# A change to a kernel

A Trainium2 kernel in raw Bass. Each change is traced through the code before it is run; then its result is given, and at the end why.

## The inputs

From the reference program:

~~~python
D_MODEL = 1024
BATCH = 1
SEQ = 256
DEPTH = 2
GDN_HEADS = 4
GDN_DK = 128
GDN_DV = 128
CONV_WIDTH = 4
GDN_CHUNK = 64
ATT_HEADS = 4
ATT_DH = 128
IDX_HEADS = 4
IDX_DH = 64
TOPK_MAX = 256
Q_BLOCK = 128
GLA_HEADS = 4
GLA_DK = D_MODEL // 2 // GLA_HEADS
GLA_DV = D_MODEL // GLA_HEADS
GLA_RANK = 16
GLA_TAU = 16.0
GLA_CHUNK = 64
N_GROUPS = 4
EXPERTS_PER_GROUP = 8
N_EXPERTS = N_GROUPS * EXPERTS_PER_GROUP
TOP_K_EXPERTS = 2
D_EXPERT = 512
MOE_BLOCK = 128
ROPE_THETA = 10000.0
EPS = 1e-6
GDN_QK = GDN_HEADS * GDN_DK
GDN_V = GDN_HEADS * GDN_DV
ATT_W = ATT_HEADS * ATT_DH
EVEN_SPLITS = [GDN_QK, GDN_QK, GDN_V, GDN_V, GDN_HEADS, GDN_HEADS,
               ATT_W, ATT_W, ATT_W, IDX_HEADS * IDX_DH, IDX_DH, IDX_HEADS]
EVEN_IN = int(sum(EVEN_SPLITS))
EVEN_MIX = GDN_V + ATT_W
ODD_SPLITS = [GLA_HEADS * GLA_DK, GLA_HEADS * GLA_DK, GLA_HEADS * GLA_DV,
              GLA_HEADS * GLA_DV, GLA_RANK]
ODD_IN = int(sum(ODD_SPLITS))
ODD_MIX = GLA_HEADS * GLA_DV
def setup_inputs(seed=0):
    out = dict(first_inputs(seed))
    for name, value in second_inputs(seed + 1).items():
        if name != "x":
            out[name + "_2"] = value
    return out
def setup_inputs(seed=0):
    import zlib
    import numpy as np
    out = dict(_drawn_inputs(seed))
    spreads = {}
    factors = {'norm_mix': 3.481,
     'norm_ffn': 2.97,
     'gdn_dt_bias': 8.0,
     'gdn_out_norm': 7.42,
     'gla_b_gate2': 4.635,
     'gla_out_norm': 8.0,
     'router_group_b': 8.0,
     'router_exp_b': 6.865,
     'hawk_norm_2': 6.181,
     'hawk_gate_a_b_2': 8.0,
     'hawk_gate_x_b_2': 8.0,
     'hawk_mem_norm_2': 8.0,
     'nsa_norm_2': 8.0,
     'nsa_pe_k_2': 8.0,
     'nsa_pe_v_2': 12.903,
     'nsa_mem_norm_2': 8.0,
     'final_norm_2': 7.961}
    for name, (base, spread) in spreads.items():
        noise = np.random.default_rng([zlib.crc32(name.encode()), seed]).standard_normal(out[name].shape)
        drawn = base * np.exp(spread * noise) if base else spread * noise
        out[name] = jnp.asarray(drawn.astype(out[name].dtype))
    for name, factor in factors.items():
        out[name] = (out[name] * factor).astype(out[name].dtype)
    return out
~~~

## The kernel

This version passes the check below. Parts that the changes do not touch are left out, as marked.

~~~python
from contextlib import ExitStack
import numpy as np
import concourse.bass as bass
from concourse import mybir
F32 = mybir.dt.float32
I32 = mybir.dt.int32
U32 = mybir.dt.uint32
ALU = mybir.AluOpType
ACT = mybir.ActivationFunctionType
AX = mybir.AxisListType
P = 128
T = 256
TT = T // P
D = 1024
KD = D // P
# ... lines 16 to 45 left out
C_IDENT = 0
# ... lines 47 to 65 left out
def constants():
# ... lines 67 to 76 left out
    for t in range(TT):
# ... lines 78 to 82 left out
        for n, ok in enumerate(kinds):
# ... lines 84 to 103 left out
    for at, dim in ((C_INV, 128), (C_INV + 64, IDX_DH)):
# ... lines 105 to 108 left out
        self.sem, self.n, self.start = sem, 0, 0
    def up(self, k=1):
        self.n += k
        return self.sem
    def at(self, k):
        return self.start + k
# ... lines 115 to 129 left out
for _name, _rows in (("norm_mix", 16), ("hawk_norm_2", 8), ("nsa_norm_2", 8), ("hawk_mem_norm_2", 8),
                     ("nsa_mem_norm_2", 8), ("hawk_conv_b_2", 8), ("hawk_gate_a_b_2", 8), ("hawk_gate_x_b_2", 8),
                     ("hawk_lambda_2", 8), ("gla_b_gate2", 4)):
    COL_A[_name] = (sum(n for _, n in COL_A.values()), _rows)
ROWS_A = sum(n for _, n in COL_A.values())
COL_B = {}
for _name, _rows in (("gdn_conv_w", 48), ("hawk_conv_w_2", 32), ("nsa_pe_k_2", 16), ("nsa_pe_v_2", 16)):
    COL_B[_name] = (sum(n for _, n in COL_B.values()), _rows)
ROWS_B = sum(n for _, n in COL_B.values())
# ... lines 139 to 141 left out
def program(nc, A, consts, dists, out, last_stage=None):
    with ExitStack() as ctx, ExitStack() as end:
        names = {}
        def sb(stack, name, shape, dt=F32):
            names[name] = names.get(name, 0) + 1
            return stack.enter_context(nc.sbuf_tensor(name if names[name] == 1 else f"{name}_{names[name]}", shape, dt))
        def sem(name):
            return ctx.enter_context(nc.semaphore(name))
# ... lines 150 to 156 left out
        ada_bias = sb(ctx, "ada_bias", [P, 2, 4, KD])
# ... lines 158 to 160 left out
        bank = [ctx.enter_context(nc.psum_tensor(f"bank{i}", [P, 512], F32)) for i in range(8)]
        expert_out = nc.dram_tensor("expert_out", (EXPERTS * CAP, D), F32, kind="Internal").ap()
        gate_rows = nc.dram_tensor("gate_rows", (2, EXPERTS, T), F32, kind="Internal").ap()
        ident = kc[:, C_IDENT:C_IDENT + P]
# ... lines 165 to 180 left out
        vector_steps = Signal(sem("vector_steps"))
# ... lines 182 to 185 left out
        def cols_of(w, k0, nk, parts):
            width = sum(n for _, n in parts)
            dmas, at = [], 0
            for c0, n in parts:
# ... lines 190 to 193 left out
        first = {}
        def group(name):
            first[name] = len(chunks)
# ... lines 197 to 218 left out
        for layer in range(2):
            if layer == 0:
# ... lines 221 to 224 left out
                for n, parts in enumerate([[(c0, 512)] for c0 in (0, 512, 1024, 1536, 2056, 2568, 3080)] + [[(2048, 8), (3592, 324)]]):
                    even_at.append(len(chunks))
                    cols_of(w, 0, KD, parts)
# ... lines 228 to 239 left out
            else:
                for n, j in enumerate((6, 0, 1, 4, 5, 2, 3)):
# ... lines 242 to 270 left out
            cols_of(A[name][0], 0, 16, [(0, PHI)])
        group("nsa_out")
        for half in range(2):
            cols_of(A["nsa_w_out_2"][0], 0, 8, [(512 * half, 512)])
            cols_of(A["nsa_w_out_2"][0], 8, 2, [(512 * half, 512)])
        met = Signal(sem("stage_met"))
        whole = end.enter_context(nc.Block())
        landed_at = {}
        freed = {}
        issued = [0]
        def slot(c):
            nk, width, _ = chunks[c]
            return ring[:, c % RING, 0:nk * width].rearrange("p (k n) -> p k n", k=nk)
        def whole_slot(c):
            return ring[:, c % RING, :]
        def load_chunk(sp, c):
            for at, n, src in chunks[c][2]:
                dst = whole_slot(c) if at is None else slot(c)[:, :, at:at + n]
                sp.dma_start(dst, src).then_inc(landed[c % RING].up(16), 16)
            landed_at[c] = landed[c % RING].n
        for c in range(len(chunks)):
            before = landed_at.get(c - RING, 0)
            landed_at[c] = before + 16 * len(chunks[c][2])
        def fill_ring(sp, last):
            while issued[0] < min(len(chunks), last + 1 + RING):
                c = issued[0]
                if c >= RING:
                    s, n = freed[c - RING]
                    sp.wait_ge(s, n)
                load_chunk(sp, c)
                issued[0] += 1
        def arrived(pe, c):
            pe.wait_ge(landed[c % RING].sem, landed_at[c])
        def frees(c0, n):
            for j in range(n):
                freed[c0 + j] = (chunk_used.sem, chunk_used.n + j + 1)
        signals = {}
        def signal(name):
            s = signals.setdefault(name, None) or Signal(sem(name))
            signals[name] = s
            s.start = s.n
            return s
        memory_kv = sb(ctx, "gates0", [P, 2, D])
        st_first = ctx.enter_context(ExitStack())
        router_w = sb(st_first, "router_w", [P, 2, KD, GROUPS + EXPERTS])
        router_b = sb(st_first, "router_b", [1, 2, GROUPS + EXPERTS])
        router_in, bias_in = signal("router_in"), signal("ada_bias_in")
        consts_in, tables_in = signal("consts_in"), signal("tables_in")
        spare_in = [signal(f"spare{n}_landed") for n in range(2)]
        gates = [memory_kv, sb(st_first, "gates1", [P, 2, D])]
        mod = [sb(st_first, f"mod{layer}", [P, 4, KD]) for layer in range(2)]
        cond = sb(st_first, "cond", [P, KD, 32])
        memory_kT = {name: memory_kv[:, n, 0:512].rearrange("p (m t) -> p m t", m=2) for n, name in enumerate(("hawk", "nsa"))}
        memory_v = {name: memory_kv[:, n, 512:].rearrange("p (t d) -> p t d", t=TT) for n, name in enumerate(("hawk", "nsa"))}
        def turn_tiles(pe, src, per_bank):
            for b in range(4):
                for k in (2 * b, 2 * b + 1):
                    for t in range(TT):
                        at = (k % 2) * T + t * P
                        last = nc.tensor.transpose(bank[b][:, at:at + P], src[:, t, k * P:(k + 1) * P], ident)
                last.then_inc(per_bank.up(), 1)
        def keep_warm(dst, n):
            for _ in range(n):
                nc.tensor.matmul(dst[:, 0:C_EARLY - 1], ident, kc[:, 0:C_EARLY - 1], start=True, stop=True)
        def condition_products(c, dst, cond, bias=None):
            for k in range(KD):
                g = k % 4
                if k == 4 and bias is not None:
                    nc.tensor.matmul(dst[0:32, :], ident[:, 0:32], bias, start=False, stop=False)
                last = nc.tensor.matmul(dst[32 * g:32 * g + 32, :], cond[:, k, :], slot(c)[:, k, :], start=(k < 4), stop=(4 <= k))
            return last
        def condition_rows(c, q, dsts, cond):
            for j in range(4):
                for n in range(2):
                    g = 2 * ((j + q) % 2) + n
                    last = nc.tensor.matmul(dsts[j][32 * g:32 * g + 32, :], cond[:, 2 * q + n, :], slot(c)[:, n, 512 * j:512 * (j + 1)],
                                            start=(q < 2), stop=(2 <= q))
            return last
        def sum_row_parts(dst, parts, which=range(4)):
            for j in which:
# ... lines 351 to 356 stand in the diff
            with ExitStack() as st:
# ... lines 358 to 363 stand in the diff
                squares, root = signal("mean_square_ready"), signal("root_ready")
                normed, turned, squared, inverse = signal("normed"), signal("tiles_turned"), signal("heads_squared"), signal("norm_inverse_ready")
                used0 = chunk_used.n
                other_parts = {}
                with Stage(whole, met) as block:
                    @block.sync
                    def _(sp):
                        sp.dma_start(kc[:, 0:C_EARLY], consts[:, 0:C_EARLY]).then_inc(consts_in.up(16), 16)
                        for c in range(4):
                            load_chunk(sp, c)
                        sp.dma_start(kc[:, C_EARLY:], consts[:, C_EARLY:]).then_inc(consts_in.up(16), 16)
                        for c in range(4, RING):
                            load_chunk(sp, c)
                        issued[0] = RING
                        fill_ring(sp, c0 + 3)
                    @block.scalar
                    def _(act):
                        act.dma_start(silu_c[:, :], flat(A["c"]).rearrange("(k p) -> p k", p=P)).then_inc(c_in.up(16), 16)
                        act.dma_start(x[:, :, :], A["x"][0].rearrange("(t p) d -> p t d", p=P)).then_inc(x_in.up(16), 16)
                        act.dma_start(first_gain[:, :], A["norm_mix"][0].rearrange("(k p) -> p k", p=P)).then_inc(bias_in.up(16), 16)
                        act.dma_start(ada_bias[:, 0, 0:2, :], A["ada_b"][0, 0:2 * D].rearrange("(q k p) -> p q k", p=P, k=KD)).then_inc(bias_in.up(16), 16)
                        act.wait_ge(c_in.sem, c_in.at(16))
                        nc.scalar.activation(silu_c[:, :], silu_c[:, :], ACT.Silu).then_inc(silu_ready.up(), 1)
                        act.wait_ge(x_in.sem, x_in.at(16))
                        nc.scalar.activation(xn[:, 1, :], x[:, 1, :], ACT.Square, accum_out=stat[:, 0, 1:2]).then_inc(squared.up(), 1)
                        act.wait_ge(squares.sem, squares.at(1))
                        nc.scalar.activation(stat[:, 2, :], stat[:, 1, :], ACT.Sqrt).then_inc(root.up(), 1)
                        act.wait_ge(inverse.sem, inverse.at(1))
                        nc.scalar.activation(xn[:, 1, :], x[:, 1, :], ACT.Identity, scale=stat[:, 0, 1:2]).then_inc(normed.up(), 1)
                        for stage_rows, table in ((rowsB, COL_B), (rowsA, COL_A)):
                            for name, (at, n) in table.items():
                                act.dma_start(stage_rows[at:at + n, :], flat(A[name]).rearrange("(r p) -> r p", p=P)).then_inc(tables_in.up(16), 16)
                        act.wait_ge(chunk_used.sem, used0 + 4)
                        for j in (0, 1):
                            nc.scalar.copy(parts[:, j, :], bank[4 + j][:, :]).then_inc(parts_copied.up(), 1)
                        act.wait_ge(mod_ready.sem, mod_ready.at(1))
                        for k in (2, 3, 6, 7):
                            nc.scalar.activation(hT[:, k, :], bank[k // 2][:, (k % 2) * T:(k % 2 + 1) * T], ACT.Identity, bias=mod[0][:, 1, k:k + 1],
                                                 scale=mod[0][:, 0, k:k + 1])
                    @block.vector
                    def _(dve):
                        dve.wait_ge(silu_ready.sem, silu_ready.at(1))
                        nc.vector.tensor_copy(cond[:, :, :], silu_c[:, :].unsqueeze(2).to_broadcast([P, KD, 32])).then_inc(cond_ready.up(), 1)
                        dve.wait_ge(x_in.sem, x_in.at(16))
                        nc.vector.tensor_tensor_reduce(xn[:, 0, :], x[:, 0, :], x[:, 0, :], 1.0, 0.0, ALU.mult,
                                                       ALU.add, stat[:, 0, 0:1]).then_inc(vector_steps.up(), 1)
                        dve.wait_ge(vector_steps.sem, vector_steps.n)
                        dve.wait_ge(squared.sem, squared.at(1))
                        nc.vector.tensor_scalar(stat[:, 1, :], stat[:, 0, :], 1.0 / D, EPS, ALU.mult, ALU.add).then_inc(squares.up(), 1)
                        dve.wait_ge(root.sem, root.at(1))
                        nc.vector.reciprocal(stat[:, 0, :], stat[:, 2, :]).then_inc(inverse.up(), 1)
                        dve.wait_ge(inverse.sem, inverse.n)
                        nc.vector.tensor_scalar(xn[:, 0, :], x[:, 0, :], stat[:, 0, 0:1], None, ALU.mult).then_inc(normed.up(), 1)
                        dve.wait_ge(chunk_used.sem, used0 + 4)
# ... lines 418 to 427 stand in the diff
                        dve.wait_ge(turned.sem, turned.at(4))
                        for k in (0, 1, 4, 5):
                            nc.vector.tensor_scalar(hT[:, k, :], bank[k // 2][:, (k % 2) * T:(k % 2 + 1) * T], mod[0][:, 0, k:k + 1],
                                                    mod[0][:, 1, k:k + 1], ALU.mult, ALU.add)
                    @block.tensor
                    def _(pe):
                        pe.wait_ge(cond_ready.sem, cond_ready.at(1))
                        for q in range(4):
                            if q == 3:
                                pe.wait_ge(consts_in.sem, consts_in.at(16))
                                pe.wait_ge(normed.sem, normed.at(TT))
                                turn_tiles(pe, xn, turned)
                            arrived(pe, c0 + q)
                            condition_rows(c0 + q, q, bank[4:8], cond).then_inc(chunk_used.up(), 1)
                            if q == 0:
                                pe.wait_ge(consts_in.sem, consts_in.at(16))
                            if q < 3:
# ... lines 445 to 455 stand in the diff
        def ada_products(dve, acc, n):
            c = vector_chunks[n][0]
            dst = acc[:, (n // 2) % 2, n % 2, :]
            if n >= 4:
                dve.wait_ge(ada_summed.sem, n // 2 - 1)
            arrived(dve, c)
            for k in range(KD):
                w, by = slot(c)[:, k, :], silu_c[:, k:k + 1]
                if k == 0:
                    ins = nc.vector.tensor_scalar(dst, w, by, None, ALU.mult)
                else:
                    ins = nc.vector.scalar_tensor_tensor(dst, w, by, dst, ALU.mult, ALU.add)
                if k < KD - 1:
                    ins.then_inc(vector_steps.up(), 1)
                    dve.wait_ge(vector_steps.sem, vector_steps.n)
            ins.then_inc(ada_taken.up(), 1)
        def ada_sum(pe, acc, n, banks):
            kind = vector_chunks[2 * n][2] // 2
            pe.wait_ge(ada_taken.sem, 2 * n + 2)
            if n:
                pe.wait_ge(ada_kept.sem, n)
            whole = acc[:, n % 2, :, :].rearrange("p h n -> p (h n)")
            for k in range(KD):
                if kind in (2, 5):
                    if k < 2:
                        last = nc.tensor.matmul(banks[k][:, :], ones, acc[:, n % 2, k, :], start=True, stop=True)
                elif kind < 2:
                    last = nc.tensor.matmul(banks[0][:, k:k + 1], whole[:, k * P:(k + 1) * P], ones[:, 0:1], start=True, stop=True)
                else:
                    for half in range(2):
                        last = nc.tensor.matmul(banks[0][half * 64:half * 64 + 64, k:k + 1], acc[:, n % 2, half, k::KD], ones[:, 0:1], start=True, stop=True)
            last.then_inc(ada_summed.up(), 1)
        def ada_keep(dve, n, banks):
            layer, kind = vector_chunks[2 * n][1], vector_chunks[2 * n][2] // 2
            dve.wait_ge(ada_summed.sem, n + 1)
            dve.wait_ge(bias_in.sem, bias_in.n)
            if kind in (2, 5):
                for h in range(2):
                    g = gates[layer][:, kind // 3, h * 512:(h + 1) * 512]
                    ins = nc.vector.tensor_tensor(g, banks[h][:, :], g, ALU.add)
                ins.then_inc(ada_kept.up(), 1)
                return
            half, shift = kind // 3, kind % 3 == 0
            row = mod[layer][:, 2 * half + (1 if shift else 0), :]
            ins = nc.vector.tensor_tensor(row, banks[0][:, 0:KD], ada_bias[:, layer, 2 * half + kind % 3, :], ALU.add)
            if not shift:
                ins.then_inc(vector_steps.up(), 1)
                dve.wait_ge(vector_steps.sem, vector_steps.n)
                gain = ffn_gain[:, layer, :] if half else col("norm_mix", 8 * layer, KD)
                ins = nc.vector.scalar_tensor_tensor(row, row, 1.0, gain, ALU.add, ALU.mult)
            ins.then_inc(ada_kept.up(), 1)
        def load_tables(act):
            for layer in range(2):
                for half in range(2):
                    act.dma_start(gates[layer][:, half, :], A["ada_b"][layer, (3 * half + 2) * D:(3 * half + 3) * D].partition_broadcast(P))\
                        .then_inc(bias_in.up(16), 16)
                act.dma_start(ada_bias[:, layer, 2:4, :], A["ada_b"][layer, 3 * D:5 * D].rearrange("(q p k) -> p q k", p=P, k=KD)).then_inc(bias_in.up(16), 16)
            act.dma_start(ada_bias[:, 1, 0:2, :], A["ada_b"][1, 0:2 * D].rearrange("(q k p) -> p q k", p=P, k=KD)).then_inc(bias_in.up(16), 16)
            act.dma_start(ffn_gain[:, :, :], A["norm_ffn"].rearrange("l (p k) -> p l k", k=KD)).then_inc(bias_in.up(16), 16)
        def load_routers(act):
            for layer in range(2):
                act.dma_start(router_w[:, layer, :, 0:GROUPS], A["router_group_w"][layer].rearrange("(p k) g -> p k g", p=P)).then_inc(router_in.up(16), 16)
                for g in range(GROUPS):
                    at = GROUPS + PER_GROUP * g
                    act.dma_start(router_w[:, layer, :, at:at + PER_GROUP], A["router_exp_w"][layer, g].rearrange("(p k) e -> p k e", p=P))\
                        .then_inc(router_in.up(16), 16)
            act.dma_start(router_b[:, :, 0:GROUPS], A["router_group_b"].unsqueeze(0)).then_inc(router_in.up(16), 16)
            act.dma_start(router_b[:, :, GROUPS:], A["router_exp_b"].rearrange("l g e -> l (g e)").unsqueeze(0)).then_inc(router_in.up(16), 16)
        def norm_stage(src, gain, shift, dst, load=None, xn=None):
            with ExitStack() as st:
                strided = xn is not None
                if xn is None:
                    xn = sb(st, "xn", [P, TT, D])
                def row(a, t, turned_k):
                    if not strided:
                        return a[:, t, :]
                    return a[:, t, :].rearrange("p (k q) -> p q k", k=KD) if turned_k else a[:, t, :].rearrange("p (q k) -> p q k", k=KD)
                stat = sb(st, "stat", [P, 3, TT])
                squares, root = signal("mean_square_ready"), signal("root_ready")
                normed, turned, squared, inverse = signal("normed"), signal("tiles_turned"), signal("heads_squared"), signal("norm_inverse_ready")
# ... lines 536 to 624 left out
        def project_stage(c0, plan, src, pairs=4, tensor_work=None, scalar_work=None, vector_work=None, at=None):
            at = at or [c0 + j for j in range(len(plan))]
            for j, c in enumerate(at):
# ... lines 628 to 632 left out
            with Stage(whole, met) as block:
# ... lines 634 to 637 left out
                def _(pe):
                    for j, (kind, _) in enumerate(plan):
# ... lines 640 to 646 left out
                def _(act):
                    for j, (_, evacuate) in enumerate(plan):
# ... lines 649 to 658 left out
        def to_tokens(dst, at=0, n=512, scale=1.0, src_at=0):
            return lambda pair: [(dst[:, t, at:at + n], pair[t][:, src_at:src_at + n], scale) for t in range(TT)]
        def to_channels(dst, m0, scale=1.0):
            return lambda pair: [(dst[:, m0 + 2 * b:m0 + 2 * b + 2, :], pair[b][:, :].rearrange("p (m t) -> p m t", m=2), scale)
                                 for b in range(2)]
        def out_stage(c0, parts, src, gate, after):
            n = 2 * len(parts)
# ... lines 666 to 668 left out
            last_k = parts[-1][0] + parts[-1][1] - 1
            with ExitStack() as st:
# ... lines 671 to 701 left out
                with Stage(whole, met) as block:
# ... lines 703 to 715 left out
                    def _(pe):
                        def out_part(t, half):
                            for i, (k0, nk) in enumerate(parts):
                                c = c0 + half * len(parts) + i
# ... lines 720 to 728 left out
                        def turn(t):
                            pe.wait_ge(normed.sem, normed.at(2 * t + 2))
                            for k in range(KD):
                                last = nc.tensor.transpose(turned_tile(t, k), xn[:, t, k * P:(k + 1) * P], ident)
# ... lines 733 to 747 left out
                        if not final:
                            if not more:
                                keep_warm(bank[0], 6)
# ... lines 751 to 754 left out
                    def _(dve):
                        def add(t, half):
                            if t < TT - 1:
                                dve.wait_ge(part_ready.sem, part_ready.at(half + 1))
                            else:
                                dve.wait_ge(chunk_used.sem, used0 + (half + 1) * len(parts))
# ... lines 761 to 848 left out
        def even_mixer(mixed, rowsA, rowsB, cond, acc):
            with ExitStack() as st:
# ... lines 851 to 856 left out
                with ExitStack() as st_att:
# ... lines 858 to 862 left out
                    with ExitStack() as st_raw:
# ... lines 864 to 885 left out
                        def turn_tables(pe):
                            pe.wait_ge(tables_in.sem, tables_in.n)
                            nc.tensor.transpose(bank[6][:, 0:ROWS_A], rowsA[:, :], ident[0:ROWS_A, 0:ROWS_A])
                            nc.tensor.transpose(bank[7][:, 0:ROWS_B], rowsB[:, :], ident[0:ROWS_B, 0:ROWS_B]).then_inc(tables_turned.up(), 1)
# ... lines 890 to 895 left out
                        def convolve_and_rotate(dve, evacuated):
# ... lines 897 to 912 left out
                            for n, (src, dst) in enumerate(((qb, qr), (kb, kr))):
# ... lines 914 to 988 left out
        def sparse_attention(mixed, qr, kr, ir, vb, small, qb, kb, cond, acc, conv, gdn_gates, rn, vec):
            scale = float(P) ** -0.5
            with ExitStack() as st:
# ... lines 992 to 999 left out
                with Stage(whole, met) as block:
# ... lines 1001 to 1005 left out
                    def _(dve):
                        nc.vector.tensor_copy(beta.rearrange("p (t h) -> p t h", t=TT), small[:, :, 0:H])
                        for n, (dst, m0, m, s) in enumerate(((qT, 0, 2, scale), (qT, 2, 2, scale), (kT, 0, 2, 1.0), (kT, 2, 2, 1.0),
# ... lines 1009 to 1013 left out
                    def _(pe):
                        tiles = [qr[:, :, h, :] for h in range(H)] + [kr[:, :, h, :] for h in range(H)]
                        tiles += [ir[:, :, 2 * m:2 * m + 2, :] for m in range(3)]
                        for n, tile in enumerate(tiles):
                            for t in range(TT):
                                at = (n % 2) * T + t * P
                                src = tile[:, t] if n < 8 else tile[:, t].rearrange("p h d -> p (h d)")
                                last = nc.tensor.transpose(bank[n // 2][:, at:at + P], src, ident)
# ... lines 1022 to 1025 left out
                c0 = first["ada_second"]
                frees(c0, 4)
                used0 = chunk_used.n
                parts = acc[:, :, :, :].rearrange("p a b n -> p (a b) n")
                rel_done, parts_copied, picked = signal("index_scores_taken"), signal("mod_parts_copied"), signal("mod_parts_summed")
# ... lines 1031 to 1039 left out
                with Stage(whole, met) as block:
# ... lines 1041 to 1044 left out
                    def _(pe):
# ... lines 1046 to 1062 left out
                        sum_row_parts(bank[0], parts).then_inc(picked.up(), 1)
# ... lines 1064 to 1068 left out
                        for t in range(TT):
                            pe.wait_ge(normal.sem, normal.at(t + 1))
                            for h in range(H):
                                for b in range(TT):
                                    at = ((h % 2) * TT + b) * P
                                    last = nc.tensor.transpose(bank[4 * t + h // 2][:, at:at + P], probs[:, t, h, b * P:(b + 1) * P], ident)
# ... lines 1075 to 1083 left out
                    def _(dve):
# ... lines 1085 to 1110 left out
                        dve.wait_ge(picked.sem, picked.at(1))
                        nc.vector.tensor_tensor(mod[1][:, 1, :], bank[0][:, 0:KD], ada_bias[:, 1, 0, :], ALU.add)
                        step(nc.vector.tensor_tensor(mod[1][:, 0, :], bank[0][:, KD:2 * KD], ada_bias[:, 1, 1, :], ALU.add))
                        nc.vector.scalar_tensor_tensor(mod[1][:, 0, :], mod[1][:, 0, :], 1.0, col("norm_mix", 8, KD), ALU.add, ALU.mult)
                        step(nc.vector.tensor_scalar(keep[:, :, :], score[:, :, :], TAKEN, -NEG, ALU.is_equal, ALU.mult))
                        step(nc.vector.scalar_tensor_tensor(keep[:, :, :], keep[:, :, :], NEG, causal, ALU.add, ALU.add))
                        for t in range(TT):
# ... lines 1118 to 1123 left out
                            nc.vector.tensor_reduce(stat[:, t, 0, :], probs[:, t, :, :], AX.X, ALU.max, negate=True).then_inc(shifted.up(), 1)
# ... lines 1125 to 1141 left out
                    def _(act):
# ... lines 1143 to 1152 left out
                        for j in range(4):
                            act.wait_ge(chunk_used.sem, used0 + j + 1)
                            nc.scalar.copy(parts[:, j, :], bank[(0, 1, 4, 5)[j]][:, :]).then_inc(parts_copied.up(), 1)
# ... lines 1156 to 1171 left out
        def delta_rule(mixed, conv, za, gates, rn):
            U = TT * H
            with ExitStack() as st:
# ... lines 1175 to 1179 left out
                with Stage(whole, met) as block:
# ... lines 1181 to 1188 left out
                    def _(pe):
                        for b in range(4):
                            for i in range(2 * TT):
                                j = 2 * TT * b + i
                                last = nc.tensor.matmul(bank[1 + b][:, i * P:(i + 1) * P], rn[:, 0, j:j + 1].to_broadcast([P, P]), ident,
# ... lines 1194 to 1199 left out
                with ExitStack() as st_d:
# ... lines 1201 to 1213 left out
                    with Stage(whole, met) as block:
# ... lines 1215 to 1236 left out
                        def _(dve):
# ... lines 1238 to 1259 left out
                            wideI = ident.unsqueeze(1).to_broadcast([P, U, P])
# ... lines 1261 to 1283 left out
                        def _(pe):
# ... lines 1285 to 1294 left out
                            for u in range(U):
                                last = nc.tensor.matmul(bank[(7, 0)[u // H]][:, (u % H) * P:(u % H + 1) * P], step[:, u, :], ident, start=True, stop=True)
                            last.then_inc(products.up(), 1)
                            pe.wait_ge(masked.sem, masked.at(1))
                            for u in range(U):
                                last = nc.tensor.transpose(bank[1 + u // H][:, (u % H) * P:(u % H + 1) * P], invT[:, u, :], ident)
# ... lines 1301 to 1323 left out
                with ExitStack() as st_o:
# ... lines 1325 to 1341 left out
                    with Stage(whole, met) as block:
                        @block.tensor
                        def _(pe):
                            for u in range(U):
                                nc.tensor.transpose(unit_cols(0, u), kT(u), ident)
                                vT = conv[:, 2 * H + u % H, (u // H) * P:(u // H + 1) * P]
                                last = nc.tensor.transpose(unit_cols(2, u), vT, ident)
# ... lines 1349 to 1370 left out
                            keep_warm(bank[6], 12)
# ... lines 1372 to 1420 left out
        def routing_stage(layer, st, gate_free, routes, parts, gate_halves, mem, plainT, first_sort):
# ... lines 1422 to 1440 left out
            parts_copied, picked = signal("mod_parts_copied"), signal("mod_parts_summed")
            mem_turned, mem_copied = signal("inputs_turned"), signal("inputs_copied")
            mem_banks = (1, 3, 7, 1)
            with Stage(whole, met) as block:
                @block.scalar
                def _(act):
# ... lines 1447 to 1449 left out
                    for j in range(len(gate_halves)):
                        nc.scalar.copy(parts[:, j, :], bank[part_banks[j]][:, :]).then_inc(parts_copied.up(), 1)
# ... lines 1452 to 1459 left out
                    def copy_gate(j):
                        act.wait_ge(picked.sem, picked.at(j + 1))
# ... lines 1462 to 1471 left out
                def _(pe):
# ... lines 1473 to 1479 left out
                    def turn_memory(b):
                        for k in (2 * b, 2 * b + 1):
                            for t in range(TT):
                                at = (k % 2) * T + t * P
                                last = nc.tensor.transpose(bank[mem_banks[b]][:, at:at + P], mem[:, t, k * P:(k + 1) * P], ident)
# ... lines 1485 to 1488 left out
                    def sum_gate(j):
                        pe.wait_ge(parts_copied.sem, parts_copied.at(j + 1))
                        nc.tensor.matmul(bank[part_banks[j]][:, :], pick.to_broadcast([P, P]), parts[:, j, :],
                                         start=True, stop=True).then_inc(picked.up(), 1)
# ... lines 1493 to 1510 left out
                    keep_warm(bank[4], 3)
                @block.vector
                def _(dve):
# ... lines 1514 to 1551 left out
                    nc.vector.tensor_reduce(mostf[:, :], bank[5][:, TT * EXPERTS:(TT + 1) * EXPERTS], AX.X, ALU.max)
# ... lines 1553 to 1580 left out
                    nc.vector.tensor_reduce(rowf[:, :, :], choice[:, :, 0:2, :], AX.X, ALU.add).then_inc(vector_steps.up(), 1)
# ... lines 1582 to 1588 left out
        def experts_stage(layer, gates, xn, gain, shift, parts, gate_halves, taken, mem, room, spare, final_row, final_row_in, next_gain, next_shift):
            c0 = first[f"experts{layer}"]
# ... lines 1591 to 1593 left out
            with ExitStack() as st:
# ... lines 1595 to 1622 left out
                with ExitStack() as st_r:
                    routing_stage(layer, st_r, hid_free, (gains, slots, row, most, spot, late_w, weight), parts, gate_halves, mem, plainT,
# ... lines 1625 to 1663 left out
                def chunk_of(e, part):
                    n = 3 * e + part
                    return c0 + n - sum(m < n for m in spare_parts[layer]) + sum(e >= 2 * pair for pair in bounds)
# ... lines 1667 to 1693 left out
                for n, pair in enumerate(bounds):
                    freed[first[f"{after_pair[pair]}_mem"]] = (chunk_used.sem, used0 + n + 1)
                chunk_used.n += len(bounds)
                values_ready, memory_kept, memory_scaled = signal("memory_values_ready"), signal("memory_kept"), signal("memory_scaled")
                def memory_products(pe, pair, value_bank, key_bank):
                    n, name = bounds.index(pair), after_pair[pair]
                    c = first[f"{name}_mem"]
# ... lines 1701 to 1776 left out
                with Stage(whole, met) as block:
# ... lines 1778 to 1809 left out
                    def _(pe):
                        fullest = pe.value_load(most[0:1, 0:1], min_val=0, max_val=T)
                        with pe.If(fullest <= CAP):
# ... lines 1813 to 1815 left out
                            def turn_tokens(e):
                                pe.wait_ge(rows_copied.sem, e + 1)
                                for c in range(KD // NQ):
                                    last = nc.tensor.transpose(bank[1][:, c * P:(c + 1) * P], own_rows[:, c * P:(c + 1) * P], ident)
# ... lines 1820 to 1838 left out
                            def two_experts(pair, i, peeled, closing=False):
                                for q in range(2):
# ... lines 1841 to 1860 left out
                                    if closing and q == 1:
                                        keep_warm(bank[3], 4)
                                    weights_in(pe, pair, i, q, 2)
                                    pe.wait_ge(hidT_ready.sem, e + 1)
                                    if closing and q == 0:
                                        pe.wait_ge(late_ready.sem, 1)
                                        for late_q in range(2):
                                            for t in range(TT):
                                                for h in range(NQ):
                                                    cols = slice(late_q * T + t * P, late_q * T + (t + 1) * P)
                                                    last = nc.tensor.matmul(bank[7][quarters[h], cols], late[:, late_q, t, :], ident, start=True, stop=True)
# ... lines 1872 to 1880 left out
                            keep_warm(bank[2], 2)
# ... lines 1882 to 1889 left out
                            keep_warm(bank[4], 4)
                            add_late(1)
                            keep_warm(bank[4], 14 if layer else 9)
                        with pe.Else():
                            for t in range(TT):
                                last = nc.tensor.transpose(bank[6][0:EXPERTS, t * P:(t + 1) * P], weight[:, t, 0, :], ident)
# ... lines 1896 to 2083 left out
        def gla_mixer(mixed):
# ... lines 2085 to 2090 left out
            with ExitStack() as st:
# ... lines 2092 to 2120 left out
                with Stage(whole, met) as block:
# ... lines 2122 to 2125 left out
                    def _(pe):
# ... lines 2127 to 2210 left out
                        keep_warm(bank[6], 15)
                    @block.scalar
                    def _(act):
# ... lines 2214 to 2229 left out
                        for i, (dst, scale) in enumerate(((qT, float(P) ** -0.5), (kT, 1.0))):
# ... lines 2231 to 2259 left out
                    def _(dve):
# ... lines 2261 to 2301 left out
                        for n in range(LEVELS + 1):
# ... lines 2303 to 2310 left out
                            if n == 1:
                                dve.wait_ge(scored.sem, scored.at(1))
                                keep_scores(ident, 4)
# ... lines 2314 to 2338 left out
        def attention_stage(units, depth=2):
            n = len(units)
            with ExitStack() as st:
# ... lines 2342 to 2351 left out
                def blocks(unit):
                    out = []
                    for s, (_, _, _, _, values) in enumerate(unit["segs"]):
# ... lines 2355 to 2359 left out
                with Stage(whole, met) as block:
                    @block.tensor
                    def _(pe):
                        for u in range(n + 3):
                            if u < n:
                                if u >= 2:
                                    pe.wait_ge(shifted.sem, shifted.at(u - 1))
                                for s, (q, k, nk, _, _) in enumerate(units[u]["segs"]):
                                    last = nc.tensor.matmul(score_bank(u, s)[:, 0:nk], q, k, start=True, stop=True)
                                last.then_inc(scored.up(), 1)
                            if u >= 3:
# ... lines 2371 to 2376 left out
                                for i, (s, k0, keys, v) in enumerate(bl):
# ... lines 2378 to 2380 left out
                            if 2 <= u < n + 2:
                                w = u - 2
                                pe.wait_ge(normal.sem, normal.at(w + 1))
                                for i, (s, k0, keys, _) in enumerate(blocks(units[w])):
                                    last = nc.tensor.transpose(bank[4 + i // 4][0:keys, (i % 4) * P:(i % 4 + 1) * P],
                                                               probs[:, w % 3, s, k0:k0 + keys], ident)
                                last.then_inc(turned.up(), 1)
                    @block.vector
                    def _(dve):
                        for u in range(n + 4):
                            if u < n:
                                dve.wait_ge(scored.sem, scored.at(u + 1))
                                for s, (_, _, nk, bias, _) in enumerate(units[u]["segs"]):
# ... lines 2394 to 2401 left out
                                for a, b in groups(units[u]):
                                    nk = units[u]["segs"][a][2]
                                    ins = nc.vector.tensor_reduce(stat[:, u % 3, a, 0:1], probs[:, u % 3, a:b, 0:nk], AX.XY, ALU.max, negate=True)
# ... lines 2405 to 2461 left out
        def recurrence_work(st, yT, za, raw, room):
# ... lines 2463 to 2471 left out
            def load_gates(act):
                act.wait_ge(cleared.sem, cleared.at(1))
                for n, name in enumerate(("hawk_gate_a_w_2", "hawk_gate_x_w_2")):
# ... lines 2475 to 2571 left out
        def hawk_layer():
            G = len(DIL)
            with ExitStack() as st:
                yT = sb(st, "hawk_yT", [P, 14, T])
                with ExitStack() as st_a:
# ... lines 2577 to 2608 left out
                    project_stage(first["hawk_in"], plan, hT, 3, tensor_work, scalar_work, vector_work)
# ... lines 2610 to 2620 left out
                out_stage(first["hawk_out"], [(0, 8), (8, 6)], yT, None, {"gain": col("nsa_norm_2"), "shift": None, "dst": hT, "xn": None})
        def nsa_layer():
            G = 2
            KV = 2 * G
            with ExitStack() as st:
# ... lines 2626 to 2669 left out
                def rows_and_gates(dve, evacuated):
# ... lines 2671 to 2673 left out
                    for i, name in enumerate(("nsa_pe_k_2", "nsa_pe_v_2")):
# ... lines 2675 to 2689 left out
                project_stage(first["nsa_in"], [("channel", to_channels(qT, 0, -HD ** -0.5)), ("channel", to_channels(qT, 4, -HD ** -0.5)),
# ... lines 2691 to 2697 left out
                for t in range(TT):
                    keys = (t + 1) * P
                    for j in range(NSA_H // 2):
# ... lines 2701 to 2706 left out
                        units.append({"heads": heads, "parts": 2, "keys": keys, "cmp": (t, j),
# ... lines 2708 to 2710 left out
                for t in range(TT):
                    for j in range(H // 2):
# ... lines 2713 to 2717 left out
                        units.append({"heads": heads, "parts": 1, "keys": T, "cmp": None, "gates": None,
                                      "out": (yT[:, 8 + j, t * P:(t + 1) * P], mq[:, 2 + j, t * P:(t + 1) * P])})
                pair_attention(units, zeros, qT, cmp_kT, cmp_v, cmp_bias, gates)
                out_stage(first["nsa_out"], [(0, 8), (8, 2)], yT, None, {"row": "final_norm_2"})
        def pair_attention(units, zeros, qT, cmp_kT, cmp_v, cmp_bias, gates):
            n, AHEAD = len(units), 3
            with ExitStack() as st:
# ... lines 2725 to 2736 left out
                def segments(u):
                    return [(par, part) for par in range(2) for part in range(units[u]["parts"])]
                def score(u, par):
                    m, keys = units[u]["parts"], units[u]["keys"]
# ... lines 2741 to 2743 left out
                with Stage(whole, met) as block:
                    @block.tensor
                    def _(pe):
                        def scores(u):
                            for par, head in enumerate(units[u]["heads"]):
# ... lines 2749 to 2761 left out
                        keep_warm(bank[4], 6)
                        pe.wait_ge(c_norm.sem, c_norm.at(1))
                        for t in range(TT):
                            for g in range(2):
                                last = nc.tensor.transpose(bank[5][:, (2 * t + g) * P:(2 * t + g + 1) * P],
                                                           cs[:, 2 * t + g, :, :, :], ident)
                        last.then_inc(c_turned.up(), 1)
                        for u in range(n + 1):
                            if u < n:
# ... lines 2771 to 2777 left out
                                for par in range(2):
                                    i = 0
                                    for part in range(units[u]["parts"]):
                                        for b in range(nb):
                                            last = nc.tensor.transpose(bank[4 + par][:, i * P:(i + 1) * P], seg(u, par, part)[:, b * P:(b + 1) * P], ident)
                                            i += 1
                                    last.then_inc(turned.up(), 1)
                            if u >= 1:
# ... lines 2786 to 2796 left out
                                blocks = units[w]["parts"] * (units[w]["keys"] // P)
                                nb = units[w]["keys"] // P
                                for i in range(blocks):
                                    for par, head in enumerate(units[w]["heads"]):
# ... lines 2801 to 2807 left out
                    def _(dve):
# ... lines 2809 to 2817 left out
                        def normalize(u):
                            m, keys = units[u]["parts"], units[u]["keys"]
# ... lines 2820 to 2841 left out
                        step(nc.vector.tensor_reduce(cflat[0], flat_cs, AX.X, ALU.min))
# ... lines 2843 to 2845 left out
                        step(nc.vector.tensor_reduce(cflat[1], flat_cs, AX.X, ALU.add))
# ... lines 2847 to 2856 left out
                        for u in range(n + 1):
                            if u < n:
                                dve.wait_ge(turned.sem, turned.at(2 * u + 2))
                                blocks = units[u]["parts"] * (units[u]["keys"] // P)
# ... lines 2861 to 2871 left out
                    def _(act):
# ... lines 2873 to 2883 left out
                        for u in range(n):
                            act.wait_ge(turned.sem, turned.at(2 * u + 1))
                            blocks = units[u]["parts"] * (units[u]["keys"] // P)
# ... lines 2887 to 2896 left out
        def compress(rows, w2k, w2v, cmp_kT, cmp_v):
            c0 = first["nsa_phi"]
# ... lines 2899 to 2902 left out
            with ExitStack() as st:
# ... lines 2904 to 2907 left out
                with Stage(whole, met) as block:
# ... lines 2909 to 2929 left out
                    def _(pe):
# ... lines 2931 to 2938 left out
                        keep_warm(bank[4], 1)
                        pe.wait_ge(hid_ready.sem, hid_ready.at(1))
                        for m in range(2):
                            last = nc.tensor.transpose(bank[1][:, m * 64:(m + 1) * 64], hid[:, m * P:(m + 1) * P], ident[0:64, 0:64])
                        last.then_inc(turned.up(), 1)
                        keep_warm(bank[4], 2)
# ... lines 2945 to 2952 left out
                        keep_warm(bank[4], 3)
# ... lines 2954 to 2961 left out
        for layer in range(2):
            with ExitStack() as st:
# ... lines 2964 to 2968 left out
                parts = sb(st, "gate_parts", [P, 4, 512])
# ... lines 2970 to 2979 left out
                final_row, final_row_in = parts[:, 2:4, :].rearrange("p a n -> p (a n)"), signal("gain_row_in")
                out_stage(first[("even_out", "gla_out")[layer]], [(0, KD)], hT, gates[layer][:, 0, :],
                          {"gain": mod[layer][:, 2, :], "shift": mod[layer][:, 3, :], "dst": hT, "xn": xn, "gates": gate_halves, "mem": mem, "junk": taken, "spare_loads": spare_loads})
                next_gain, next_shift = (col("hawk_norm_2"), None) if layer else (mod[1][:, 0, :], mod[1][:, 1, :])
                experts_stage(layer, gates[layer], xn, mod[layer][:, 2, :], mod[layer][:, 3, :], parts, gate_halves, taken, mem, room, spare, final_row, final_row_in,
# ... lines 2985 to 3011 left out
~~~

## The check

Each version is built for the chip and then run in the instruction-level simulator with its race detector on. The run must end, and the outputs must be finite and agree with the reference within bounds. A version can fail by a data race, a semaphore race, a deadlock, NaN or inf, wrong values, a read of memory that it has not written, or a refusal by the build. The simulator fills memory that was never written with NaN and refuses most reads of bytes that still belong to an earlier tile.

## Change 1, to the kernel above

~~~diff
--- before.py
+++ after.py
@@ -351,6 +351,10 @@
                 for m in range(4):
                     last = nc.tensor.matmul(dst[:, 4 * j + m:4 * j + m + 1], parts[:, j, m * P:(m + 1) * P], pick, start=True, stop=True)
             return last
+        def turn_row_parts(dst, parts, j):
+            for m in range(4):
+                last = nc.tensor.transpose(dst[:, m * P:(m + 1) * P], parts[:, j, m * P:(m + 1) * P], ident)
+            return last
         def head_stage(rowsA, rowsB, cond):
             c0 = first["ada_first"]
             frees(c0, 4)
@@ -358,6 +362,7 @@
                 xn = sb(st, "xn", [P, TT, D])
                 stat = sb(st, "stat", [P, 3, TT])
                 parts = sb(st, "mod_parts", [P, 4, 512])
+                row_sums = sb(st, "mod_row_sums", [P, 2 * KD])
                 c_in, x_in = signal("vector_in"), signal("operands_in")
                 silu_ready, cond_ready = signal("silu_c_ready"), signal("cond_ready")
                 parts_copied, picked, mod_ready = signal("mod_parts_copied"), signal("mod_parts_summed"), signal("mod_ready")
@@ -418,10 +423,15 @@
                         for j in (2, 3):
                             nc.vector.tensor_copy(parts[:, j, :], bank[4 + j][:, :]).then_inc(vector_steps.up(), 1)
                             other_parts[j] = vector_steps.n
-                        dve.wait_ge(picked.sem, picked.at(1))
                         dve.wait_ge(bias_in.sem, bias_in.at(32))
-                        nc.vector.tensor_tensor(mod[0][:, 1, :], bank[4][:, 0:KD], ada_bias[:, 0, 0, :], ALU.add)
-                        nc.vector.tensor_tensor(mod[0][:, 0, :], bank[4][:, KD:2 * KD], ada_bias[:, 0, 1, :], ALU.add).then_inc(vector_steps.up(), 1)
+                        for n, j in enumerate((0, 2, 1, 3)):
+                            dve.wait_ge(picked.sem, picked.at(n + 1))
+                            four = bank[4 + j][:, :].rearrange("p (m g r) -> p m g r", m=4, g=4)[:, :, :, 0]
+                            nc.vector.tensor_reduce(row_sums[:, 4 * j:4 * j + 4], four, AX.X, ALU.add).then_inc(vector_steps.up(), 1)
+                            other_parts.setdefault("first sum", vector_steps.n)
+                        dve.wait_ge(vector_steps.sem, vector_steps.n)
+                        nc.vector.tensor_tensor(mod[0][:, 1, :], row_sums[:, 0:KD], ada_bias[:, 0, 0, :], ALU.add)
+                        nc.vector.tensor_tensor(mod[0][:, 0, :], row_sums[:, KD:2 * KD], ada_bias[:, 0, 1, :], ALU.add).then_inc(vector_steps.up(), 1)
                         dve.wait_ge(vector_steps.sem, vector_steps.n)
                         nc.vector.scalar_tensor_tensor(mod[0][:, 0, :], mod[0][:, 0, :], 1.0, first_gain[:, :], ALU.add, ALU.mult).then_inc(mod_ready.up(), 1)
                         dve.wait_ge(mod_ready.sem, mod_ready.at(1))
@@ -445,11 +455,11 @@
                                 keep_warm(bank[0], 4)
                         for n in range(2):
                             pe.wait_ge(parts_copied.sem, parts_copied.at(n + 1))
-                            sum_row_parts(bank[4], parts, [n])
+                            turn_row_parts(bank[4 + n], parts, n).then_inc(picked.up(), 1)
                             pe.wait_ge(vector_steps.sem, other_parts[n + 2])
-                            last = sum_row_parts(bank[4], parts, [n + 2])
-                        last.then_inc(picked.up(), 1)
-                        keep_warm(bank[5], 3)
+                            turn_row_parts(bank[6 + n], parts, n + 2).then_inc(picked.up(), 1)
+                        pe.wait_ge(vector_steps.sem, other_parts["first sum"])
+                        keep_warm(bank[4], 4)
         ada_taken, ada_summed, ada_kept = signal("ada_chunk_taken"), signal("ada_summed"), signal("ada_kept")
         for n, (c, _, _) in enumerate(vector_chunks):
             freed[c] = (ada_taken.sem, n + 1)
~~~

### Trace

1. The diff, in order.
 - Hunk 1 adds `turn_row_parts(dst, parts, j)`: four 128×128 transposes of `parts[:, j, :]` into one bank, with `ident`.
 - Hunk 2 adds `row_sums`, [128, 16] fp32, on the head stage's stack.
 - Hunk 3 (Vector) drops the single `picked.at(1)` wait and the reads of `bank[4][:, 0:16]`. It adds four waits on `picked`, four `tensor_reduce` from banks 4, 6, 5, 7 into `row_sums`, a dict entry `"first sum"`, and a wait on `vector_steps`.
 - Hunk 4 (Tensor) replaces the `sum_row_parts` matmuls with transposes into banks 4, 6, 5, 7, each raising `picked`. It adds a wait on `vector_steps` and moves the warm-up from bank 5 (3 matmuls) to bank 4 (4 matmuls).

2. Values: is every row of a bank filled? `condition_rows` writes `dsts[j][32 * g:32 * g + 32, :]` with `g = 2 * ((j + q) % 2) + n`. For j=0, q=0 gives g=0,1; q=1 gives g=2,3; q=2 gives g=0,1 with start=False; q=3 gives g=2,3. For j=1 the pairs swap. All 128 rows of each of banks 4 to 7 are written before the copies to `parts`, so the full-height transposes read written, finite data.

3. Which rows must be summed? `cond` is `silu_c` broadcast over 32 columns, so the 32 rows of a group are equal and one row of each group suffices. After the transpose, element [p, m*128 + r'] of bank 4+j is `parts[r', j, m*128 + p]`. The view `"p (m g r) -> p m g r"` with m=4, g=4 leaves r=32. Index 0 of r picks r' = 0, 32, 64, 96, giving a [128, 4, 4] operand with steps 128 and 32. Reducing X adds the four groups and leaves [128, 4]. The definition of `pick` is in a left-out line, but the sum over four groups is what the product itself needs, since the groups hold disjoint parts of the contraction.

4. Placement: j=0 writes columns 0:4, j=1 4:8, j=2 8:12, j=3 12:16, and 2*KD = 16. The old code put block m of part j in column `4 * j + m`, which is the same layout. Columns 0:8 go with `ada_bias[:, 0, 0, :]` and 8:16 with `ada_bias[:, 0, 1, :]`, as in the removed lines. The values agree.

5. Do the counts of `picked` name the right banks? Tensor order: n=0 turns bank 4 (j=0), count 1; bank 6 (j=2), count 2; n=1 turns bank 5 (j=1), count 3; bank 7 (j=3), count 4. Vector walks j = 0, 2, 1, 3 with `picked.at(1)` to `at(4)`, reading banks 4, 6, 5, 7. They match one to one. Each increment sits on the fourth transpose of its bank; the Trainium skill says matmuls complete in program order, so all four blocks have landed.

6. Banks 4 to 7 held the condition products. Could a transpose overwrite one still being copied? Bank 4: ACT copies it and raises `parts_copied` to 1; Tensor awaits `parts_copied.at(1)`. Bank 5: `at(2)`. Bank 6: Tensor awaits `other_parts[2]`, the step of the Vector copy of bank 6. Bank 7: `other_parts[3]`. The same waits order the reads of `parts`. While Tensor writes bank 4, ACT may read 5 and Vector 6 or 7, which are different banks. No collision there.

7. The other direction: a reduction reading while Tensor writes. Vector reads bank 4 after count 1; Tensor then writes 6, 5, 7 and, last, bank 4 in `keep_warm(bank[4], 4)`. That is preceded by `pe.wait_ge(vector_steps.sem, other_parts["first sum"])`. Which number is that? `setdefault` is called on each trip, after `up()`, but only the first trip stores; it stores the count raised by the reduction of j=0, which is bank 4. Any later Vector read of bank 4? The two `tensor_tensor` lines now read `row_sums`, and the final loop reads banks 0 and 2. The warm-up is ordered behind the only reader, and bank 5 is no longer touched by it while its sum may be running.

8. Is the dict entry there when Tensor's body asks for it? The passing code already reads `other_parts[n + 2]`, filled by the Vector body, from the Tensor body below it. The new key is filled by that same body in the same way.

9. Vector's own chain. The four reductions write disjoint columns and each raises `vector_steps`; `dve.wait_ge(vector_steps.sem, vector_steps.n)` follows the last, so `row_sums` is complete before the two additions. The Trainium skill warns that a same-engine read after write needs a semaphore, and here there is one. The second addition raises the count, is awaited, then `mod_ready` follows as before. `row_sums` has no other reader, and the columns are all written before the first read.

10. Deadlock: Tensor's new wait needs the first reduction, which needs `bias_in.at(32)` and `picked.at(1)`. The first is met by two DMAs ACT issues at its start (`first_gain`, `ada_bias`), 16 each. The second was raised by Tensor before its wait. No Tensor work after the wait is needed by Vector or ACT in this stage. The waiting closes with no cycle.

11. Semaphore names reused later: `picked` ends at 4 above its start in place of 1. `signal(name)` sets `s.start = s.n`, so later stages with `"mod_parts_summed"` wait relative to the new total. Only Tensor raises `picked` here, and only Vector raises `vector_steps`, so no foreign increment can meet these waits.

12. Legality. Transposes are fp32 [128, 128] from SBUF into PSUM with a square `ident`, whose bytes are awaited by `consts_in.at(16)` before `turn_tiles`, earlier on the same queue. Every block lies inside one 512-column bank. The skill page on PSUM warns about 1- and 2-byte transposes and about accumulation groups sharing a bank; the data are 4-byte and nothing accumulates after the turn. The reduction has one PSUM input and an fp32 SBUF output. `row_sums` costs 64 bytes a partition.

13. ACT's use of banks 1 and 3 after `mod_ready`: the chain through `picked` still puts it behind `turn_tiles`, earlier in Tensor's order. The lines of `Stage` that separate this stage from the next are left out; the trailing warm-up existed before on a neighbouring bank.

14. Weighing: no step leads to a failure. The riskiest new access is the warm-up into bank 4 after its transposed sums are read, closed by the wait on `other_parts["first sum"]`. The forecast is a pass.

Verdict before the run: it passes the check (chance of passing: 93 in 100).

### Result

The version passed the check. It also gave the right result on a Trainium2 chip.

## Why change 1 passed

A near version failed with a data race:

~~~text
PsumBankConflict: PSUM bank conflict (core 0): DVE READ(bank5) and the earlier PE WRITE(bank5) both use PSUM bank 5, partitions 0-31, and nothing orders them: the earlier instruction is PE instruction #79 and engine DVE is only synchronized with PE instructions through #72.
Prior Instruction I-232 :  PE Matmult out=[dt.float32@bank5_set:[[512, 128], [1, 256]]] in=[dt.float32@kc_set:[[2157, 128], [1, 256]], dt.float32@kc_set:[[2157, 128], [1, 128]]] start_tensor_calc=True stop_tensor_calc=True tile_size=(128, 128) tile_position=(0, 0) 
[cut]
~~~

From that version to this one:

~~~diff
--- before.py
+++ after.py
@@ -429,4 +429,5 @@
                             four = bank[4 + j][:, :].rearrange("p (m g r) -> p m g r", m=4, g=4)[:, :, :, 0]
                             nc.vector.tensor_reduce(row_sums[:, 4 * j:4 * j + 4], four, AX.X, ALU.add).then_inc(vector_steps.up(), 1)
+                            other_parts.setdefault("first sum", vector_steps.n)
                         dve.wait_ge(vector_steps.sem, vector_steps.n)
                         nc.vector.tensor_tensor(mod[0][:, 1, :], row_sums[:, 0:KD], ada_bias[:, 0, 0, :], ALU.add)
@@ -458,5 +459,6 @@
                             pe.wait_ge(vector_steps.sem, other_parts[n + 2])
                             turn_row_parts(bank[6 + n], parts, n + 2).then_inc(picked.up(), 1)
-                        keep_warm(bank[5], 3)
+                        pe.wait_ge(vector_steps.sem, other_parts["first sum"])
+                        keep_warm(bank[4], 4)
         ada_taken, ada_summed, ada_kept = signal("ada_chunk_taken"), signal("ada_summed"), signal("ada_kept")
         for n, (c, _, _) in enumerate(vector_chunks):
~~~

The delicate place is the warm-up after the four turns. `keep_warm` writes a PSUM bank with results nobody uses, while the Vector engine is still summing banks 4, 6, 5, 7 in that order. In this version the warm-up goes to bank 4, behind `pe.wait_ge(vector_steps.sem, other_parts["first sum"])`. The key is stored by `setdefault` on the first trip only, so the count is that of the reduction of bank 4, the last Vector read of that bank in this block. The matmuls therefore start after that read, and banks 5 to 7 are left alone.

The near version kept `keep_warm(bank[5], 3)` with no such wait. Vector reads bank 5 on its third trip, after `picked.at(3)`, which orders it behind the turn of bank 5 but not behind the warm-up issued later. The message shows this: a DVE read of bank 5 against a PE Matmult from `kc_set` of 256 columns, PE instruction #79, with DVE synchronized only through #72. The operands fit `keep_warm`, which multiplies `ident` by `kc`. The skill page on PSUM gives the rule: two engines on one bank and quadrant must be ordered; the chip does not arbitrate.

The trace in hindsight. The forecast was right. Step 7 decided it: the stored count belongs to the bank 4 reduction, and no later Vector line of the block reads bank 4. Step 6 supplies the earlier half, the copies out of banks 4 to 7 before the turns. Steps 3 and 13 touched left-out lines, the definition of `pick` and `Stage`; the pass settles both in the simulator, and the correct chip result supports the values.

To carry over. When warm-up matmuls write a PSUM bank and the reads out of the banks are split into several, check that the warm-up waits for the last read of the very bank it overwrites; a wait on the producer's count orders the reader only behind the producer.
